# A change to a kernel

A Trainium2 kernel in raw Bass. Each change is traced through the code before it is run; then its result is given, and at the end why.

## The inputs

From the reference program:

~~~python
D_MODEL = 1024
BATCH = 1
SEQ = 128
DEPTH = 2
DEC_BATCH = 1
DEC_SEQ = 256
PAST_LEN = 128
GRID_W = 64
HEAD_DIM = 64
NA_HEADS = 6
NA_WIN_ROWS = 8
NA_WIN_COLS = 16
RET_HEADS = 6
RET_CHUNK = 128
DIFF_HEADS = 4
DIFF_D = 32
DIFF_DV = 64
NA_W = NA_HEADS * HEAD_DIM
RET_W = RET_HEADS * HEAD_DIM
DIFF_W = DIFF_HEADS * DIFF_DV
MIX_W = NA_W + RET_W + DIFF_W
IN_SPLITS = (NA_W, NA_W, NA_W, RET_W, RET_W, RET_W, RET_W, DIFF_W, DIFF_W, DIFF_W)
IN_COLS = sum(IN_SPLITS)
N_GROUPS = 4
EXPERTS_PER_GROUP = 8
N_EXPERTS = N_GROUPS * EXPERTS_PER_GROUP
TOP_K_IN_GROUP = 2
EXPERT_FF = 256
Q_BLOCK = 128
ROPE_BASE = 10000.0
LN_EPS = 1e-5
NEG_INF = -1e30
ALPHA = (2.0 * DEPTH) ** 0.25
BETA = (8.0 * DEPTH) ** -0.25
kernel_name = 'hybrid_na_retention_diffattn_hmoe_flow_step'
~~~

The reference program's inputs, by name, type and shape:

~~~text
x_prompt: float32 [1, 128, 1024]
x_sample: float32 [1, 256, 1024]
c: float32 [1, 1024]
cache_na_k: float32 [1, 2, 128, 6, 64]
cache_na_v: float32 [1, 2, 128, 6, 64]
state_ret: float32 [1, 2, 2, 6, 64, 64]
cache_diff_k: float32 [1, 2, 128, 4, 64]
cache_diff_v: float32 [1, 2, 128, 4, 64]
c_ctx: float32 [1024]
w_mod: float32 [2, 1024, 6144]
b_mod: float32 [2, 6144]
w_in: float32 [2, 1024, 3456]
na_rel_bias: float32 [2, 6, 15, 31]
ret_decay: float32 [2, 2, 6]
ret_gn_w: float32 [2, 384]
ret_gn_b: float32 [2, 384]
diff_lambda: float32 [2, 4, 32]
diff_norm_w: float32 [2, 256]
w_out: float32 [2, 1024, 1024]
ln1_w: float32 [2, 1024]
ln1_b: float32 [2, 1024]
router_group: float32 [2, 1024, 4]
router_expert: float32 [2, 1024, 32]
exp_w_gate: float32 [2, 32, 1024, 256]
exp_w_up: float32 [2, 32, 1024, 256]
exp_w_down: float32 [2, 32, 256, 1024]
ln2_w: float32 [2, 1024]
ln2_b: float32 [2, 1024]
~~~

## The kernel

This version passes the check below. Parts that the changes do not touch are left out, as marked.

~~~python
import math
from collections import deque
from contextlib import ExitStack
import numpy as np
import concourse.bass as bass
from concourse import mybir
F32 = mybir.dt.float32
I32 = mybir.dt.int32
U32 = mybir.dt.uint32
ALU = mybir.AluOpType
ACT = mybir.ActivationFunctionType
AX = mybir.AxisListType
P = 128
D = 1024
DEPTH = 2
CTX = 128
LAT = 256
TOKENS = CTX + LAT
TILES = TOKENS // P
CH = D // P
GRID_W = 64
HD = 64
# ... lines 23 to 25 left out
RET_HEADS = 6
DIFF_HEADS = 4
DIFF_D = 32
NA_W = NA_HEADS * HD
# ... lines 30 to 32 left out
GROUPS = 4
PER_GROUP = 8
EXPERTS = GROUPS * PER_GROUP
# ... lines 36 to 38 left out
NEG_INF = -1e30
ALPHA = (2.0 * DEPTH) ** 0.25
# ... lines 41 to 43 left out
SLOTS = 64
ROUNDS_MAX = TOKENS // SLOTS
PAIRS = EXPERTS // 2
GPAIRS = PER_GROUP // 2
# ... lines 48 to 50 left out
ROWS = 1 + 2 * TOKENS
RING = 12
UNIT = 2048
UCOL = UNIT // CH
MOD_W = UNIT
# ... lines 56 to 60 left out
assert sum(w for _, w in WIN) == IN_COLS
# ... lines 62 to 64 left out
EXTRA = 2
PLACES = RING + EXTRA
# ... lines 67 to 82 left out
NKC = PN + 3 * PN_W
ARENA = NKC + NA_W
C_NV, C_RK, C_RV, C_RG, C_DQ, C_DK, C_DV = 0, 384, 768, 1152, 1536, 1792, 2048
C_NAO, C_RETO, C_DIFFO = C_DK, C_RK, C_DQ
MIXT = 3072
LNW, LNB = 5120, 12288
# ... lines 89 to 96 stand in the diff
K_COS = K_IOTA + SLOTS
K_SIN = K_COS + 64
# ... lines 99 to 102 left out
K_SEL = K_J + 1
K_TB4 = K_SEL + 8
K_TB32 = K_TB4 + GROUPS
K_ROW = K_TB32 + EXPERTS
K_EMPTY = K_ROW + TILES
K_THR = K_EMPTY + 1
K_MHALF = K_THR + ROUNDS_MAX
K_TOK = K_MHALF + 3
K_CODE = K_TOK + TILES
K_16 = K_CODE + OVER_CODES
K_COLS = K_16 + ROUNDS_MAX - 2
# ... lines 114 to 126 left out
        for a, at in enumerate((pos // GRID_W, pos % GRID_W)):
# ... lines 128 to 218 left out
JOBS, DRAIN, BANK, FRONT = front_order()
# ... lines 220 to 235 left out
def loads_of(l):
# ... lines 237 to 239 left out
    loads += [("wout", u) for u in range(OUT_UNITS)] + [("rows", n) for n in ROW_FILLS]
    return loads + early_units(l + 1) + USE_ORDER
def releases_of(l):
    gone = early_units(0) if l == 0 else []
# ... lines 244 to 250 stand in the diff
    free = deque((p, None) for p in range(RING))
    for l in range(DEPTH):
        gone = deque(releases_of(l))
        for unit in loads_of(l):
# ... lines 255 to 257 left out
            place, before = free.popleft()
            count[place] += unit[0] != "rows"
            spots[l, unit] = (place, count[place], before)
        left = [(spots[l, u][0], (l, u)) for u in gone if spots[l, u][0] < RING]
        assert len(left) == RING
        items.append(left[:PAIR_UNITS])
        free = deque(left[PAIR_UNITS:] + [(p, (l, ("item", m))) for m, (p, _) in enumerate(items[l])])
# ... lines 265 to 270 stand in the diff
def col_of_win(u):
    c = WIN[u][0]
# ... lines 273 to 275 left out
        self.sem, self.step, self.start = sem, step, start
    def at(self, i, k):
        return i * self.step + (k + self.start)
class Chain:
    def __init__(self, eng, signal, i):
        self.eng, self.links, self.i, self.n = eng, signal, i, 0
    def link(self, ins, wait=lambda eng, signal, value: eng.wait_ge(signal.sem, value)):
        self.n += 1
        ins.then_inc(self.links.sem, 1)
        wait(self.eng, self.links, self.links.at(self.i, self.n))
def build(nc, x_prompt, x_sample, c, cache_na_k, cache_na_v, state_ret, cache_diff_k, cache_diff_v, c_ctx,
# ... lines 287 to 290 left out
    rows = nc.dram_tensor("expert_rows", (ROWS, D), F32).ap()
    h2d = nc.dram_tensor("token_rows", (1 + TOKENS, D), F32).ap()
    modd = nc.dram_tensor("mod_rows", (DEPTH, MOD_BLOCKS - 1, 2, MOD_W), F32).ap()
    toeplitz = nc.dram_tensor("toeplitz", (DEPTH, 2, GRID_W, NA_HEADS * 6 * GRID_W), F32).ap()
    with ExitStack() as ctx:
        def sb(name, shape, dt=F32):
            return ctx.enter_context(nc.sbuf_tensor(name, shape, dt))
        def signal(name, step=0, start=0):
            s = Signal(ctx.enter_context(nc.semaphore(name)), step, start)
            if start:
                started.append(s)
            return s
        started = []
        ring = sb("ring", [P, RING, UNIT])
        arena = sb("arena", [P, ARENA])
        x = sb("x", [P, TILES, D])
        kc = sb("kc", [P, K_COLS])
# ... lines 308 to 334 left out
        ln_s = sb("ln_s", [P, TILES, 20])
        ocount = sb("ocount", [1, DEPTH + 1], I32)
        items = sb("items", [1, DEPTH * ITEMS_MAX], I32)
        ps = ctx.enter_context(nc.psum_tensor("ps", [P, 8, 512], F32))
        ident = kc[:, K_ID:K_ID + P]
        ones = kc[:, K_ONE:K_ONE + P]
        def at(base, *dims):
            n = math.prod(dims)
            v = arena[:, base:base + n]
            if len(dims) == 2:
                return v.rearrange("p (a b) -> p a b", a=dims[0])
            if len(dims) == 3:
                return v.rearrange("p (a b c) -> p a b c", a=dims[0], b=dims[1])
            return v
# ... lines 349 to 369 left out
        h2, h2T = at(H2, TILES, D), at(H2T, CH, TOKENS)
        xr = [at(XR + D * i, D) for i in range(2)]
        xgT = [at(XGT + D * i, CH, P) for i in range(2)]
        gsel = at(GSEL, TILES, PER_GROUP, SLOTS)
        osel = at(GSEL, TILES, 2, SLOTS)
        sil = [at(HIDDEN + FF * i, FF) for i in range(2)]
        hid = [at(HIDDEN + 2 * FF + FF * i, FF) for i in range(2)]
        hidT = [at(HIDDEN + 4 * FF + FF * i, 2, P) for i in range(2)]
        yb = [at(YB + D * i, D) for i in range(2)]
        gath = [at(i, 2, D) for i in GATH]
# ... lines 380 to 386 stand in the diff
        tab = route(TILES, PAIRS, 4)
        idxf = route(PAIRS * 2)
        idxu = route(PAIRS * 2).bitcast(U32)
        oidxf = route(2)
        oidxu = route(2).bitcast(U32)
        logit = route(TILES, GROUPS + EXPERTS)
        gst = route(8, TILES)
        goh = route(TILES, GROUPS)
        gtmp = route(TILES, GROUPS)
        em = route(TILES, EXPERTS)
        et = route(TILES, EXPERTS)
# ... lines 398 to 403 stand in the diff
        found = route(ITEMS_MAX)
        later = route(ITEMS_MAX)
        steps = route(ITEMS_MAX, ROUNDS_MAX - 2)
        shift = route(ITEMS_MAX)
# ... lines 408 to 448 left out
        head_ready, head_done = signal("head_ready", N_ATT), signal("head_done", N_ATT)
        mixT_ready = signal("mixT_ready", 2 * TILES)
# ... lines 451 to 468 stand in the diff
        gate_ready, up_ready = signal("gate_ready", PAIRS, start=1), signal("up_ready", PAIRS, start=1)
        silu_done, hid_ready = signal("silu_done", PAIRS), signal("hid_ready", PAIRS, start=1)
# ... lines 471 to 485 left out
        dve_link = signal("dve_link", DVE_LINKS)
# ... lines 487 to 489 left out
        def wait_alone(eng, signal, value):
            eng.wait_ge(signal.sem, value)
            eng.sem_inc(passed.sem, 1)
# ... lines 493 to 502 left out
        def full(eng, l, unit):
            place, nth, _ = SPOT[l, unit]
            eng.wait_ge(ring_full[place].sem, 16 * nth)
        def wait_released(eng, l, unit):
            kind, *what = unit
            if kind == "early":
                eng.wait_ge(early_ready.sem, early_ready.at(what[0], what[1] + 1))
            elif kind in ("win", "mod"):
                eng.wait_ge(job_ready.sem, job_ready.at(l, LAST_JOB[unit] + 1))
            elif kind == "wout" and what[0] < OUT_UNITS - 1:
                eng.wait_ge(wout_used.sem, wout_used.at(l, what[0] + 1))
            elif kind == "wout":
                eng.wait_ge(y_ready.sem, y_ready.at(l, TILES))
            elif kind == "rows":
                done = {"gate1": gated, "ln1": ln1_done}.get(what[0], h2_ready)
# ... lines 518 to 524 stand in the diff
            else:
                wait_alone(eng, down_ready, down_ready.at(l, PAIRS))
                eng.wait_ge(o_down.sem, o_down.at(items_before(eng, l + 1), 0))
        def wait_drained(eng, l, *whose):
            for e, done in (("act", job_act), ("dve", job_dve)):
                own = [DRAINED[e][j] for j in whose if DRAIN[j] == e]
                if own:
                    eng.wait_ge(done.sem, done.at(l, max(own)))
# ... lines 533 to 535 left out
        def _(sp):
# ... lines 537 to 540 left out
            sp.dma_start(kc[:, :], shape_k).then_inc(const_in.sem, 16)
            sp.dma_start(brow[:, :], b_mod.rearrange("l (r n) -> (l r) n", n=256)).then_inc(const_in.sem, 16)
            sp.dma_start(x[:, 0, :], x_prompt.rearrange("o p d -> (o p) d")).then_inc(x_in[0].sem, 16)
            def load_rows(l, name):
                before = SPOT[l, ("rows", name)][2]
                wait_released(sp, *before)
                for k in range(2):
                    if name == "ln1":
                        src = (ln1_w, ln1_b)[k][l:l + 1]
                    else:
                        b = 1 if name in ROWS_LATE[1] else 2
                        c0 = D * ROWS_LATE[b].index(name)
                        src = modd[l, b - 1, k:k + 1, c0:c0 + D]
                    sp.dma_start(row_tile(l, name, k), src.to_broadcast([P, D])).then_inc(rows_in.sem, 16)
# ... lines 555 to 560 left out
            def load_gate2(l):
                sp.wait_ge(negmax_ready.sem, negmax_ready.at(l, N_ATT))
                for k in range(2):
                    sp.dma_start(gate2[k], modd[l, 1, k:k + 1, D:2 * D].to_broadcast([P, D])).then_inc(gate2_in.sem, 16)
            def small_loads(l):
                n = [0]
                def load(dst, src):
                    n[0] += 1
                    sp.dma_start(dst, src).then_inc(small_in.sem, 16)
                sp.wait_ge(logits_ready.sem, logits_ready.at(l, 0))
# ... lines 571 to 595 left out
            def load(l, unit):
                place, _, before = SPOT[l, unit]
# ... lines 598 to 600 left out
                if kind == "early" or kind == "mod":
                    layer, b, ch = (what[0], 0, what[1]) if kind == "early" else (l, *what)
                    dst = places_of_unit[place]
                    src = w_mod[layer, :, b * MOD_W:(b + 1) * MOD_W].rearrange("(p c) n -> p c n", p=P)[:, ch, :]
                elif kind == "win":
                    c, w = WIN[what[0]]
                    dst = places_of_unit[place].rearrange("p (c n) -> p c n", c=CH)[:, :, 0:w]
                    src = w_in[l, :, c:c + w].rearrange("(p c) n -> p c n", p=P)
                elif kind == "wout":
                    c = what[0] * UCOL
                    dst = places_of_unit[place].rearrange("p (c n) -> p c n", c=CH)
                    src = w_out[l, :, c:c + UCOL].rearrange("(c p) n -> p c n", p=P)
                else:
                    pair, part, which = what
                    dst, src = places_of_unit[place], expert_unit(l, 2 * pair + which, part)
                sp.dma_start(dst, src).then_inc(ring_full[place].sem, 16)
            def expert_unit(l, e, kind):
                w = (exp_w_gate, exp_w_up, exp_w_down)[kind]
                src = w.rearrange("l e (p c) n -> (l e) p (c n)", p=P)[bass.ds(l * EXPERTS + e, 1)]
# ... lines 620 to 672 left out
        def _(pe):
# ... lines 674 to 781 left out
            def ret_out(l, t):
# ... lines 783 to 787 left out
                for h in range(RET_HEADS):
                    cols = slice(h * HD, (h + 1) * HD)
# ... lines 790 to 831 left out
            def values(l, u):
# ... lines 833 to 839 left out
                cols = slice(h * HD, (h + 1) * HD)
# ... lines 841 to 863 left out
            def out_proj(l, t):
# ... lines 865 to 867 left out
                for u in range(OUT_UNITS):
# ... lines 869 to 875 left out
                    if t == TILES - 1 and u < OUT_UNITS - 1:
                        mm.then_inc(wout_used.sem, 1)
                mm.then_inc(y_ready.sem, 1)
            def rows_logits(l, t):
                pe.wait_ge(h2_ready.sem, h2_ready.at(l, t + 1))
                if t == 0:
                    pe.wait_ge(mixT_act.sem, mixT_act.at(l, 2 * TILES))
                else:
                    pe.wait_ge(h2T_act.sem, h2T_act.at(l, 2 * t))
                for b in range(2):
# ... lines 886 to 910 stand in the diff
                    e = 2 * (i % GPAIRS)
                    for j in range(TILES):
                        mm = pe.matmul(ps[:, IDX_BANK[k], 2 * e:2 * e + 4],
                                       gsel[:, j, e:e + 2, :].rearrange("p e s -> p (e s)"),
                                       tab[:, j, i, :], start=(j == 0), stop=(j == TILES - 1))
                mm.then_inc(idx_ready.sem, 1)
# ... lines 917 to 920 left out
            def rows_T(l, i, b):
                if b == 0:
                    pe.wait_ge(xr_in[i % 2].sem, xr_in[i % 2].at(l, 16 * (i // 2 + 1)))
                    pe.wait_ge(idx_known.sem, idx_known.at(l, min((i + 1) // GPAIRS + 2, n_steps)))
# ... lines 925 to 929 left out
            def hidden(l, i, kind):
# ... lines 931 to 937 left out
                for ch in range(CH):
                    for w in range(2):
                        weights = place_of(l, ("pair", i, kind, w))
# ... lines 941 to 951 left out
            def down(l, i):
# ... lines 953 to 957 left out
                for n in range(2):
                    for j in range(2):
                        for w in range(2):
                            weights = place_of(l, ("pair", i, 2, w))
                            mm = pe.matmul(ps[64 * w:64 * w + 64, 5 + n, :],
                                           hidT[i % 2][:, j, 64 * w:64 * w + 64],
                                           weights[:, j * D + n * 512:j * D + (n + 1) * 512],
# ... lines 965 to 971 stand in the diff
                for i in range(PAIRS):
                    hidden(l, i, 0)
# ... lines 974 to 984 left out
            def item(l, o0, i):
# ... lines 986 to 999 left out
                for kind, done in ((0, o_gate), (1, o_up)):
# ... lines 1001 to 1008 left out
                    mm.then_inc(done.sem, 1)
# ... lines 1010 to 1028 left out
            for l in range(DEPTH):
# ... lines 1030 to 1056 left out
                if l + 1 < DEPTH:
                    early_mods(l + 1, 0, 4)
                out_proj(l, 2)
# ... lines 1060 to 1069 stand in the diff
                o0 = items_before(pe, l)
                with pe.If(o1 > o0):
                    with pe.Fori(o0, o1) as i:
# ... lines 1073 to 1091 left out
        def bank_4(b):
            return ps[:, b, :].rearrange("p (a t) -> p a t", a=4)
        def job_view(j, n, dst):
            src = ps[:, BANK[j], 0:n]
            return src.rearrange("p (a b) -> p a b", b=P) if len(dst.shape) == 3 else src
        @block.scalar
        def _(act):
# ... lines 1099 to 1102 left out
            def tables(l, part):
                if part == 0:
                    act.wait_ge(lg_a.sem, lg_a.at(l, 1))
                    act.activation(lg[:, 1], lg[:, 0], ACT.Exp, scale=-1.0).then_inc(lg_b.sem, 1)
                    act.wait_ge(lg_b.sem, lg_b.at(l, 1))
                    act.activation(lg[:, 2], lg[:, 1], ACT.Ln, bias=ones[:, 0:1]).then_inc(lg_b.sem, 1)
# ... lines 1109 to 1119 left out
                elif part == 2:
                    act.wait_ge(dec_exponent.sem, dec_exponent.at(l, 1))
                    act.activation(decay[:, :, :], decay[:, :, :], ACT.Exp).then_inc(tables_ready.sem, 1)
            def drain_job(l, j):
# ... lines 1124 to 1130 left out
                elif kind == "xT":
                    if what == 0 and where == 0:
                        act.wait_ge(early_done.sem, early_done.at(l, 2))
                    k, cols = min(what, 1), slice(what * P, (what + 1) * P)
# ... lines 1135 to 1146 left out
            def early_columns(l):
                act.wait_ge(early_ready.sem, early_ready.at(l, CH + 1))
                cols = ps[:, 1, 0:4 * CH].rearrange("p (c s k) -> p s c k", s=2, k=2)
# ... lines 1150 to 1184 left out
            def copy_rows_T(l, i):
                act.wait_ge(xt_ready.sem, xt_ready.at(l, 2 * i + 1))
                act.activation(xgT[i % 2][:, 0:4, :].rearrange("p a b -> p (a b)"), ps[:, 7, :], ACT.Copy)\
                    .then_inc(xt_act.sem, 1)
# ... lines 1189 to 1213 left out
            for l in range(DEPTH):
# ... lines 1215 to 1217 left out
                for kind, i in FRONT:
# ... lines 1219 to 1227 left out
                    elif kind == "lambda":
                        act.wait_ge(lam_dot.sem, lam_dot.at(l, 1))
                        act.activation(lam[:, 2:4], lam[:, 0:2], ACT.Exp).then_inc(lam_exp.sem, 1)
# ... lines 1231 to 1241 left out
                for t in range(TILES):
                    act.wait_ge(h2_ready.sem, h2_ready.at(l, t + 1))
# ... lines 1244 to 1250 stand in the diff
                    if t == 1 and l + 1 < DEPTH:
                        early_rows(l + 1)
# ... lines 1253 to 1260 stand in the diff
                    silu(l, i)
                    if i + 1 < PAIRS:
                        copy_rows_T(l, i + 1)
# ... lines 1264 to 1266 left out
                    if i == 1:
                        act.wait_ge(h2_stored.sem, h2_stored.at(l, h2_stored.step))
                        act.dma_start(lnw, ln2_w[one].to_broadcast([P, D])).then_inc(ln2_in.sem, 16)
                        act.dma_start(lnb, ln2_b[one].to_broadcast([P, D])).then_inc(ln2_in.sem, 16)
# ... lines 1271 to 1287 left out
        def _(dve):
# ... lines 1289 to 1293 left out
            def drain_job(l, j):
# ... lines 1295 to 1301 left out
                if kind == "xT":
                    k, cols = min(what, 1), slice(what * P, (what + 1) * P)
# ... lines 1304 to 1311 left out
            def lambdas(l, chain):
                dve.wait_ge(small_in.sem, small_in.at(l, small_in.step))
                chain.link(dve.tensor_tensor(lamt[:, :, :], lamp[:, 0::2, :], lamp[:, 1::2, :], ALU.mult))
                dve.tensor_reduce(lam[:, 0:2], lamt[:, :, :], AX.X, ALU.add).then_inc(lam_dot.sem, 1)
                dve.wait_ge(lam_exp.sem, lam_exp.at(l, 1))
                chain.link(dve.tensor_tensor(lam[:, 4:5], lam[:, 3:4], lam[:, 2:3], ALU.subtract))
                dve.tensor_tensor(lam[:, 4:5], lam[:, 4:5], lamk[:, 0:1], ALU.subtract).then_inc(lam_ready.sem, 1)
# ... lines 1319 to 1338 left out
            def rotate(l, t, chain):
# ... lines 1340 to 1346 left out
                for xx in range(2):
                    src = halves[:, :, 1 - xx, :].rearrange("p (g a) d -> p g a d", a=2)
                    dst = swh[:, :, xx, :].rearrange("p (g a) d -> p g a d", a=2)
                    tab = sin[:, :, xx, :].unsqueeze(1).to_broadcast([P, 16, 2, 8])
# ... lines 1351 to 1357 left out
            def over(v, n):
                return v.unsqueeze(2).to_broadcast([P, v.shape[1], n])
# ... lines 1360 to 1386 left out
            def add_up(l, t, chain):
# ... lines 1388 to 1401 left out
                sums, mean = (norm_s[:, i, t * RET_HEADS:(t + 1) * RET_HEADS] for i in range(2))
# ... lines 1403 to 1459 left out
            def diff_moments(l, chain):
                for t in range(TILES):
                    o = pn[:, t, C_DIFFO:C_DIFFO + DIFF_W]
                    chain.link(dve.tensor_tensor(sq_d, o, o, ALU.mult))
                    chain.link(dve.tensor_reduce(diff_s[:, 0, t * DIFF_HEADS:(t + 1) * DIFF_HEADS],
                                                 heads(sq_d), AX.X, ALU.add))
                dve.tensor_scalar(diff_s[:, 1, :], diff_s[:, 0, :], 1.0 / HD, LN_EPS, ALU.mult, ALU.add)\
                    .then_inc(diff_var.sem, 1)
# ... lines 1468 to 1473 stand in the diff
            def normalise(l, t, chain):
                xt = x[:, t, :]
                if t == 0:
                    dve.wait_ge(ln2_in.sem, ln2_in.at(l, ln2_in.step))
                chain.link(dve.scalar_tensor_tensor(xt, xt, ln_s[:, t, 12:13], lnw, ALU.subtract, ALU.mult))
                dve.wait_ge(rstd2.sem, rstd2.at(l, t + 1))
                dve.scalar_tensor_tensor(xt, xt, ln_s[:, t, 15:16], lnb, ALU.mult, ALU.add).then_inc(ln2_done.sem, 1)
# ... lines 1481 to 1548 stand in the diff
                chain.link(dve.tensor_tensor(codes.rearrange(rp, i=PAIRS),
                                             pmax.unsqueeze(1).to_broadcast([P, ROUNDS_MAX - 1, PAIRS]),
                                             over(thr, PAIRS), ALU.is_gt))
                chain.link(dve.tensor_tensor(codes, codes, kc[:, K_CODE:K_CODE + OVER_CODES], ALU.mult), wait_alone)
# ... lines 1553 to 1570 left out
            def select(l, k):
                a, b = IDX_STEPS[k]
                n, e = 2 * (b - a), 2 * (a % GPAIRS)
                if a >= GPAIRS:
                    dve.wait_ge(idx_ready.sem, idx_ready.at(l, k))
                for j in range(TILES):
                    ins = dve.tensor_tensor(gsel[:, j, e:e + n, :], over(rankm[:, j, 2 * a:2 * b], SLOTS),
                                            kc[:, K_IOTA:K_IOTA + SLOTS].unsqueeze(1).to_broadcast([P, n, SLOTS]),
                                            ALU.is_equal)
                ins.then_inc(gsel_ready.sem, 1)
            def halves(bank, first, n, w):
                return slice(64 * w, 64 * w + 64), ps[64 * w:64 * w + 64, bank, 4 * first + w:4 * (first + n):2]
            def indices(l, k):
                a, b = IDX_STEPS[k]
                dve.wait_ge(idx_ready.sem, idx_ready.at(l, k + 1))
                cols = slice(2 * a, 2 * b)
                for w in range(2):
                    hp, src = halves(IDX_BANK[k], a % GPAIRS, b - a, w)
                    ins = dve.tensor_scalar(idxf[hp, cols], src, 0.5, kc[hp, K_EMPTY:K_EMPTY + 1], ALU.is_lt, ALU.mult)
                ins.then_inc(idx_link.sem, 1)
                dve.wait_ge(idx_link.sem, idx_link.at(l, k + 1))
                for w in range(2):
                    hp, src = halves(IDX_BANK[k], a % GPAIRS, b - a, w)
                    ins = dve.tensor_tensor(idxu[hp, cols], idxf[hp, cols], src, ALU.add)
                ins.then_inc(idx_known.sem, 1)
            def copy_rows_T(l, i):
                dve.wait_ge(xt_ready.sem, xt_ready.at(l, 2 * i + 2))
                dve.tensor_copy(xgT[i % 2][:, 4:8, :].rearrange("p a b -> p (a b)"), ps[:, 7, :]).then_inc(xt_dve.sem, 1)
# ... lines 1599 to 1610 left out
            def item(l, o0, i):
# ... lines 1612 to 1622 left out
                for w in range(2):
                    hp, src = halves(7, 0, 1, w)
# ... lines 1625 to 1627 left out
                for w in range(2):
                    hp, src = halves(7, 0, 1, w)
# ... lines 1630 to 1639 left out
            for l in range(DEPTH):
# ... lines 1641 to 1671 left out
                lnw1, lnb1 = (row_tile(l, "ln1", i) for i in range(2))
                for k in range(2):
                    scale2, shift2 = row_tile(l, "scale2", k), row_tile(l, "shift2", k)
                    chain.link(dve.scalar_tensor_tensor(z, scale2, 1.0, lnb1, ALU.add, ALU.mult))
                    chain.link(dve.tensor_tensor(shift2, shift2, z, ALU.add))
# ... lines 1677 to 1693 stand in the diff
                        copy_rows_T(l, i + 1)
                    if i:
                        rows_half(l, i - 1)
                    if i % GPAIRS == 0 and i // GPAIRS + 1 < GROUPS:
# ... lines 1698 to 1720 left out
        def _(pool):
# ... lines 1722 to 1748 left out
            def store(dst, src, done):
                pool.dma_start(dst, src).then_inc(done.sem, 16)
            def power(dst, src, n):
                return pool.tensor_tensor(dst, src, kc[:, K_MHALF:K_MHALF + 1].to_broadcast([P, n]), ALU.pow)
            def fetch(l, i):
# ... lines 1754 to 1756 left out
                pool.indirect_dma_start(xr[i % 2], None, h2d, bass.IndirectOffsetOnAxis(ap=idxu[:, 2 * i + 1:2 * i + 2], axis=0),
                                        bounds_check=TOKENS, oob_is_err=False).then_inc(xr_in[i % 2].sem, 16)
# ... lines 1759 to 1764 left out
            def item(l, i):
                wait_alone(pool, o_known, o_known.at(i, 1))
                wait_alone(pool, xt_ready, xt_ready.at(l, 2 * PAIRS))
                pool.indirect_dma_start(xr[0], None, h2d, bass.IndirectOffsetOnAxis(ap=oidxu[:, 1:2], axis=0),
                                        bounds_check=TOKENS, oob_is_err=False).then_inc(o_xr_in.sem, 16)
# ... lines 1770 to 1775 left out
            for l in range(DEPTH):
# ... lines 1777 to 1803 left out
                for t in range(TILES):
# ... lines 1805 to 1810 left out
                    chain.link(pool.tensor_tensor(
                        rh, rh, norm_s[:, 3, own].unsqueeze(2).to_broadcast([P, RET_HEADS, HD]), ALU.mult))
                    chain.link(pool.tensor_tensor(r, r, gnw[:, :], ALU.mult))
                    chain.link(pool.tensor_tensor(r, r, gnb[:, :], ALU.add))
                    pool.tensor_tensor(r, r, pn[:, t, C_RG:C_RG + RET_W], ALU.mult).then_inc(ret_normed.sem, 1)
# ... lines 1816 to 1822 stand in the diff
                for i in range(4):
                    fetch(l, i)
# ... lines 1825 to 1833 left out
                        item(l, i)
                for t in range(TILES):
# ... lines 1836 to 1842 stand in the diff
        'w_out', 'ln1_w', 'ln1_b', 'router_group', 'router_expert', 'exp_w_gate', 'exp_w_up', 'exp_w_down',
        'ln2_w', 'ln2_b']
# ... lines 1845 to 1862 left out
~~~

## The check

Each version is built for the chip and then run in the instruction-level simulator with its race detector on. The run must end, and the outputs must be finite and agree with the reference within bounds. A version can fail by a data race, a semaphore race, a deadlock, NaN or inf, wrong values, a read of memory that it has not written, or a refusal by the build. The simulator fills memory that was never written with NaN and refuses most reads of bytes that still belong to an earlier tile. The race detector takes semaphore waits and drains, with what follows from them, as order. Queue order serves between TensorE's matmuls and transposes, except in the row-tile case below; on another engine it does not order a compute instruction's write after an earlier compute instruction's read, whatever the distance. It also counts as data races, when nothing orders them, two engines on one PSUM bank and 32-partition quadrant, reads included; two matmuls from different row tiles of one tiling mode into one bank and quadrant; and two Pool instructions in which different Q7 cores both read or both write the same 16 partitions, the cores being counted from each operand's start partition. A wait on an engine's compute instruction covers its earlier compute instructions. Most reads of SBUF or PSUM bytes last written under another tensor's name are refused, padding included.

## Change 1, to the kernel above

~~~diff
--- before.py
+++ after.py
@@ -89,8 +89,8 @@
 Z = 6144
 H2, H2T, XR, XGT = 10240, 7168, 6144, 8192
 PLACE_12, PLACE_13 = 3072, 10240
-GSEL, HIDDEN, YB = 1536, 0, 13312
-ROUTE = 15360
+GSEL, HIDDEN = 1536, 0
+ROUTE, YB = 13312, 14768
 GATH = (6144, 8192, 3072)
 K_ID, K_TRI, K_ONE, K_A, K_B = 0, 128, 256, 384, 512
 K_IOTA = 640
@@ -244,7 +244,7 @@
     gone += sorted(LAST_JOB, key=lambda u: LAST_JOB[u])
     then = early_units(l + 1)
     gone += then[:4] + [("wout", u) for u in range(OUT_UNITS)] + [("rows", "gate1")] + then[4:]
-    gone += [("rows", n) for n in ("shift2", "scale2", "ln1")] + [("arena", p) for p in range(RING, PLACES)]
+    gone += [("rows", n) for n in ("shift2", "scale2")] + [("arena", p) for p in range(RING, PLACES)] + [("rows", "ln1")]
     return gone + USE_ORDER
 def places_of_loads():
     spots, items, count = {}, [], [0] * PLACES
@@ -265,6 +265,7 @@
     return spots, items
 SPOT, ITEM_SPOT = places_of_loads()
 IDX_STEPS = [(0, 1), (1, GPAIRS)] + [(GPAIRS * g, GPAIRS * (g + 1)) for g in range(1, GROUPS)]
+RANK_BANK = (2, 5, 3, 4)
 IDX_BANK = (6, 7, 7, 7, 7)
 def keys_of(tile):
     return P if tile == 0 else LAT + P
@@ -380,7 +381,7 @@
         def route(*dims):
             v = at(ROUTE + route.used, *dims)
             route.used += math.prod(dims)
-            assert ROUTE + route.used <= ARENA
+            assert ROUTE + route.used <= YB
             return v
         route.used = 0
         wts = route(2, TILES)
@@ -398,6 +399,7 @@
         oh = route(2, TILES, EXPERTS)
         mcount = route(TILES, EXPERTS)
         rankm = route(TILES, EXPERTS)
+        before = route(TILES, EXPERTS)
         pmax = route(PAIRS)
         codes = route(OVER_CODES)
         codes2 = route(OVER_CODES)
@@ -451,18 +453,19 @@
         mixT_act = signal("mixT_act", 2 * TILES)
         y_ready = signal("y_ready", TILES)
         wout_used = signal("wout_used", OUT_UNITS - 1)
-        gated = signal("gated", TILES)
+        gated, half_gated = signal("gated", TILES), signal("half_gated", 1)
         var1, rstd1 = signal("var1", TILES), signal("rstd1", TILES)
         ln1_done, h2_ready = signal("ln1_done", TILES), signal("h2_ready", TILES)
         h2T_ready = signal("h2T_ready", 2 * TILES)
-        h2T_act, h2T_dve = signal("h2T_act", 2 * TILES - 1), signal("h2T_dve", 1)
-        logits_ready = signal("logits_ready", 1, start=1)
-        gexp_in, gexp_done = signal("gexp_in", 2), signal("gexp_done", 2)
-        chosen, ranks_ready = signal("chosen", 1), signal("ranks_ready", 1)
+        h2T_act = signal("h2T_act", 2 * TILES)
+        logits_ready, logits_copied = signal("logits_ready", TILES, start=1), signal("logits_copied", TILES)
+        gexp_in, gexp_done = signal("gexp_in", 1), signal("gexp_done", 1)
+        chosen, ranks_ready = signal("chosen", TILES), signal("ranks_ready", TILES + 1)
+        pair0_marked = signal("pair0_marked", TILES)
         items_known = signal("items_known", 1)
         xr_zeroed = signal("xr_zeroed", 1)
         n_steps = len(IDX_STEPS)
-        gsel_ready = signal("gsel_ready", n_steps)
+        gsel_ready = signal("gsel_ready", n_steps - 1)
         idx_ready, idx_link, idx_known = signal("idx_ready", n_steps), signal("idx_link", n_steps), signal("idx_known", n_steps)
         xt_ready = signal("xt_ready", 2 * PAIRS)
         xt_act, xt_dve = signal("xt_act", PAIRS), signal("xt_dve", PAIRS)
@@ -518,7 +521,7 @@
                 eng.wait_ge(done.sem, done.at(l, TILES))
             elif kind == "arena":
                 wait_alone(eng, h2_stored, h2_stored.at(l, h2_stored.step))
-                wait_alone(eng, logits_ready, logits_ready.at(l, 1))
+                wait_alone(eng, logits_ready, logits_ready.at(l, TILES))
             elif kind == "pair":
                 done = (gate_ready, up_ready, down_ready)[what[1]]
                 eng.wait_ge(done.sem, done.at(l, what[0] + 1))
@@ -886,25 +889,36 @@
                     for i in range(4):
                         mm = pe.transpose(ps[:, 6 + b, i * P:(i + 1) * P], h2[:, t, 4 * b + i::CH], ident)
                     mm.then_inc(h2T_ready.sem, 1)
-                pe.wait_ge(h2T_act.sem, h2T_act.at(l, min(2 * t + 2, 2 * TILES - 1)))
-                if t == TILES - 1:
-                    pe.wait_ge(h2T_dve.sem, h2T_dve.at(l, 1))
+                pe.wait_ge(h2T_act.sem, h2T_act.at(l, 2 * t + 2))
+                if t:
+                    pe.wait_ge(logits_copied.sem, logits_copied.at(l, t))
                 for ch in range(CH):
                     mm = pe.matmul(ps[:, 0, t * 64:t * 64 + GROUPS + EXPERTS], h2T[:, ch, t * P:(t + 1) * P],
                                    rw[:, ch, :], start=(ch == 0), stop=(ch == CH - 1))
-                if t == TILES - 1:
-                    mm.then_inc(logits_ready.sem, 1)
-            def ranks(l):
-                pe.wait_ge(chosen.sem, chosen.at(l, 1))
-                for t in range(TILES + 1):
-                    lhs = [ones] * min(t, TILES) + ([kc[:, K_TRI:K_TRI + P]] if t < TILES else [])
-                    for i, m in enumerate(lhs):
-                        mm = pe.matmul(ps[:, 3, t * EXPERTS:(t + 1) * EXPERTS], m, mcount[:, i, :],
-                                       start=(i == 0), stop=(i == len(lhs) - 1))
-                mm.then_inc(ranks_ready.sem, 1)
+                mm.then_inc(logits_ready.sem, 1)
+            def rank_products(l, t, first):
+                out = ps[:, RANK_BANK[t], t * EXPERTS:(t + 1) * EXPERTS]
+                if first and t:
+                    pe.wait_ge(chosen.sem, chosen.at(l, t))
+                    pe.matmul(out, ones, before[:, t, :], start=True, stop=False)
+                if not first or not t:
+                    pe.wait_ge(chosen.sem, chosen.at(l, t + 1))
+                    pe.matmul(out, kc[:, K_TRI:K_TRI + P], mcount[:, t, :], start=(t == 0), stop=True)\
+                        .then_inc(ranks_ready.sem, 1)
+            def totals(l):
+                out = ps[:, RANK_BANK[TILES], 0:EXPERTS]
+                pe.matmul(out, ones, before[:, TILES - 1, :], start=True, stop=False)
+                pe.matmul(out, ones, mcount[:, TILES - 1, :], start=False, stop=True).then_inc(ranks_ready.sem, 1)
+            def first_places(l, tiles):
+                for j in tiles:
+                    pe.wait_ge(pair0_marked.sem, pair0_marked.at(l, j + 1))
+                    mm = pe.matmul(ps[:, IDX_BANK[0], 0:4], gsel[:, j, 0:2, :].rearrange("p e s -> p (e s)"),
+                                   tab[:, j, 0, :], start=(j == 0), stop=(j == TILES - 1))
+                if j == TILES - 1:
+                    mm.then_inc(idx_ready.sem, 1)
             def places_of(l, k):
                 a, b = IDX_STEPS[k]
-                pe.wait_ge(gsel_ready.sem, gsel_ready.at(l, k + 1))
+                pe.wait_ge(gsel_ready.sem, gsel_ready.at(l, k))
                 if a >= GPAIRS:
                     pe.wait_ge(xt_dve.sem, xt_dve.at(l, a - 1))
                 for i in range(a, b):
@@ -965,7 +979,6 @@
                                            start=(j == 0), stop=(j == 1))
                 mm.then_inc(down_ready.sem, 1)
             def experts(l):
-                places_of(l, 0)
                 places_of(l, 1)
                 rows_T(l, 0, 0)
                 rows_T(l, 0, 1)
@@ -1060,10 +1073,17 @@
                 rows_logits(l, 1)
                 if l + 1 < DEPTH:
                     early_mods(l + 1, 4, CH)
+                rank_products(l, 0, True)
                 rows_logits(l, 2)
                 if l + 1 < DEPTH:
                     early_columns(l + 1)
-                ranks(l)
+                rank_products(l, 1, True)
+                rank_products(l, 1, False)
+                rank_products(l, 2, True)
+                first_places(l, (0, 1))
+                rank_products(l, 2, False)
+                first_places(l, (2,))
+                totals(l)
                 experts(l)
                 wait_alone(pe, items_known, items_known.at(l, 1))
                 o1 = items_before(pe, l + 1)
@@ -1244,7 +1264,7 @@
                     if t == 0:
                         act.dma_start(h2d[0:1], h2[0:1, 0, :]).then_inc(h2_stored.sem, 16)
                     act.dma_start(h2d[1 + t * P:1 + (t + 1) * P], h2[:, t, :]).then_inc(h2_stored.sem, 16)
-                    for b in range(1 if t == TILES - 1 else 2):
+                    for b in range(2):
                         act.wait_ge(h2T_ready.sem, h2T_ready.at(l, 2 * t + b + 1))
                         act.activation(h2T[:, 4 * b:4 * b + 4, t * P:(t + 1) * P], bank_4(6 + b), ACT.Copy)\
                             .then_inc(h2T_act.sem, 1)
@@ -1253,8 +1273,7 @@
                 if l + 1 < DEPTH:
                     early_columns(l + 1)
                 act.wait_ge(gexp_in.sem, gexp_in.at(l, 1))
-                act.activation(gtmp, gtmp, ACT.Exp).then_inc(gexp_done.sem, 1)
-                act.wait_ge(gexp_in.sem, gexp_in.at(l, 2))
+                act.activation(gtmp, gtmp, ACT.Exp)
                 act.activation(gst[:, 4, :], gst[:, 4, :], ACT.Exp).then_inc(gexp_done.sem, 1)
                 copy_rows_T(l, 0)
                 for i in range(PAIRS):
@@ -1468,6 +1487,8 @@
             def moments(t, chain, var):
                 for i in range(2):
                     ins = dve.bn_stats(ln_s[:, t, 6 * i:6 * i + 6], x[:, t, 512 * i:512 * i + 512])
+                spread(t, chain, var, ins)
+            def spread(t, chain, var, ins):
                 chain.link(ins, wait_alone)
                 chain.link(dve.bn_aggr(ln_s[:, t, 12:14], ln_s[:, t, 0:12]))
                 dve.tensor_scalar(ln_s[:, t, 14:15], ln_s[:, t, 13:14], LN_EPS, None, ALU.add).then_inc(var.sem, 1)
@@ -1481,68 +1502,85 @@
             def mixed_rows(l, t, chain):
                 k = min(t, 1)
                 gate1, scale2, shift2 = (row_tile(l, name, k) for name in ("gate1", "scale2", "shift2"))
+                mean, rstd = ln_s[:, t, 12:13], ln_s[:, t, 15:16]
+                xt = x[:, t, :]
+                if t < TILES - 1:
+                    dve.wait_ge(y_ready.sem, y_ready.at(l, t + 1))
+                    dve.tensor_tensor(z.rearrange("p (a b) -> p a b", a=2), ps[:, 2 * t:2 * t + 2, :],
+                                      gate1.rearrange("p (a b) -> p a b", a=2), ALU.mult).then_inc(gated.sem, 1)
+                    dve.wait_ge(gated.sem, gated.at(l, t + 1))
+                    chain.link(dve.scalar_tensor_tensor(xt, xt, ALPHA, z, ALU.mult, ALU.add))
+                    moments(t, chain, var1)
+                else:
+                    for h, (produced, value, done) in enumerate(((wout_used, 2, half_gated), (y_ready, TILES, gated))):
+                        cols = slice(512 * h, 512 * h + 512)
+                        dve.wait_ge(produced.sem, produced.at(l, value))
+                        dve.tensor_tensor(z[:, cols], ps[:, 2 * t + h, :], gate1[:, cols], ALU.mult).then_inc(done.sem, 1)
+                        dve.wait_ge(done.sem, done.at(l, 1 if h == 0 else TILES))
+                        chain.link(dve.scalar_tensor_tensor(xt[:, cols], xt[:, cols], ALPHA, z[:, cols], ALU.mult, ALU.add))
+                        ins = dve.bn_stats(ln_s[:, t, 6 * h:6 * h + 6], xt[:, cols])
+                    spread(t, chain, var1, ins)
+                chain.link(dve.scalar_tensor_tensor(z, xt, mean, scale2, ALU.subtract, ALU.mult))
+                dve.wait_ge(rstd1.sem, rstd1.at(l, t + 1))
+                dve.scalar_tensor_tensor(h2[:, t, :], z, rstd, shift2, ALU.mult, ALU.add).then_inc(h2_ready.sem, 1)
+                if t < TILES - 1:
+                    ln1_rest(l, t, chain)
+            def ln1_rest(l, t, chain):
                 lnw1, lnb1 = (row_tile(l, "ln1", i) for i in range(2))
                 mean, rstd = ln_s[:, t, 12:13], ln_s[:, t, 15:16]
                 xt = x[:, t, :]
-                dve.wait_ge(y_ready.sem, y_ready.at(l, t + 1))
-                dve.tensor_tensor(z.rearrange("p (a b) -> p a b", a=2), ps[:, 2 * t:2 * t + 2, :],
-                                  gate1.rearrange("p (a b) -> p a b", a=2), ALU.mult).then_inc(gated.sem, 1)
-                dve.wait_ge(gated.sem, gated.at(l, t + 1))
-                chain.link(dve.scalar_tensor_tensor(xt, xt, ALPHA, z, ALU.mult, ALU.add))
-                moments(t, chain, var1)
-                chain.link(dve.scalar_tensor_tensor(z, xt, mean, scale2, ALU.subtract, ALU.mult))
-                dve.wait_ge(rstd1.sem, rstd1.at(l, t + 1))
-                dve.scalar_tensor_tensor(h2[:, t, :], z, rstd, shift2, ALU.mult, ALU.add).then_inc(h2_ready.sem, 1)
                 chain.link(dve.scalar_tensor_tensor(xt, xt, mean, lnw1, ALU.subtract, ALU.mult))
+                dve.scalar_tensor_tensor(xt, xt, rstd, lnb1, ALU.mult, ALU.add).then_inc(ln1_done.sem, 1)
+            def pick(src, weights, best, t, out, tmp, chain, n):
+                top, mark = gst[:, best, t:t + 1], gst[:, 7, t:t + 1]
+                chain.link(dve.tensor_reduce(top, src, AX.X, ALU.max))
+                chain.link(dve.scalar_tensor_tensor(tmp, src, top, kc[:, weights:weights + n], ALU.is_equal, ALU.mult))
+                chain.link(dve.tensor_reduce(mark, tmp, AX.X, ALU.max))
+                chain.link(dve.tensor_scalar(out, tmp, mark, None, ALU.is_equal))
+            def choose(l, t, chain):
+                groups, experts = logit[:, t, 0:GROUPS], logit[:, t, GROUPS:]
+                dve.wait_ge(logits_ready.sem, logits_ready.at(l, t + 1))
+                dve.tensor_copy(logit[:, t, :], ps[:, 0, t * 64:t * 64 + GROUPS + EXPERTS]).then_inc(logits_copied.sem, 1)
+                dve.wait_ge(logits_copied.sem, logits_copied.at(l, t + 1))
+                pick(groups, K_TB4, 0, t, goh[:, t, :], gtmp[:, t, :], chain, GROUPS)
+                chain.link(dve.tensor_scalar(goh[:, t, :], goh[:, t, :], -1.0, -NEG_INF, ALU.add, ALU.mult))
+                chain.link(dve.tensor_tensor(em[:, t, :].rearrange("p (g e) -> p g e", g=GROUPS),
+                                             experts.rearrange("p (g e) -> p g e", g=GROUPS),
+                                             over(goh[:, t, :], PER_GROUP), ALU.add))
+                pick(em[:, t, :], K_TB32, 1, t, oh[:, 0, t, :], et[:, t, :], chain, EXPERTS)
+                chain.link(dve.scalar_tensor_tensor(em[:, t, :], oh[:, 0, t, :], 2 * NEG_INF, em[:, t, :], ALU.mult, ALU.add))
+                pick(em[:, t, :], K_TB32, 2, t, oh[:, 1, t, :], et[:, t, :], chain, EXPERTS)
+                ins = dve.tensor_tensor(mcount[:, t, :], oh[:, 0, t, :], oh[:, 1, t, :], ALU.add)
+                if t < TILES - 1:
+                    chain.link(ins)
+                    ins = dve.tensor_tensor(before[:, t + 1, :], before[:, t, :], mcount[:, t, :], ALU.add) if t else                         dve.tensor_copy(before[:, 1, :], mcount[:, 0, :])
+                ins.then_inc(chosen.sem, 1)
+                dve.wait_ge(chosen.sem, chosen.at(l, t + 1))
                 if t == TILES - 1:
-                    dve.wait_ge(h2T_ready.sem, h2T_ready.at(l, 2 * TILES))
-                    dve.tensor_copy(h2T[:, 4:8, t * P:], bank_4(7)).then_inc(h2T_dve.sem, 1)
-                dve.scalar_tensor_tensor(xt, xt, rstd, lnb1, ALU.mult, ALU.add).then_inc(ln1_done.sem, 1)
-            def pick(src, weights, best, out, tmp, chain, groups_of):
-                w = kc[:, weights:weights + groups_of].unsqueeze(1).to_broadcast([P, TILES, groups_of])
-                chain.link(dve.tensor_reduce(gst[:, best, :], src, AX.X, ALU.max))
-                chain.link(dve.tensor_tensor(tmp, src, over(gst[:, best, :], groups_of), ALU.is_equal))
-                chain.link(dve.tensor_tensor(tmp, tmp, w, ALU.mult))
-                chain.link(dve.tensor_reduce(gst[:, 7, :], tmp, AX.X, ALU.max))
-                chain.link(dve.tensor_tensor(out, tmp, over(gst[:, 7, :], groups_of), ALU.is_equal))
-            def choose(l, chain):
-                dve.wait_ge(logits_ready.sem, logits_ready.at(l, 1))
-                chain.link(dve.tensor_copy(logit, ps[:, 0, 0:TILES * 64].rearrange("p (t e) -> p t e", t=TILES)
-                                           [:, :, 0:GROUPS + EXPERTS]))
-                pick(logit[:, :, 0:GROUPS], K_TB4, 0, goh, gtmp, chain, GROUPS)
-                dve.tensor_tensor(gtmp, logit[:, :, 0:GROUPS], over(gst[:, 0, :], GROUPS), ALU.subtract)\
-                    .then_inc(gexp_in.sem, 1)
-                chain.link(dve.tensor_scalar(goh, goh, -1.0, -NEG_INF, ALU.add, ALU.mult))
-                chain.link(dve.tensor_tensor(em.rearrange("p t (g e) -> p t g e", g=GROUPS),
-                                             logit[:, :, GROUPS:].rearrange("p t (g e) -> p t g e", g=GROUPS),
-                                             goh.unsqueeze(3).to_broadcast([P, TILES, GROUPS, PER_GROUP]), ALU.add))
-                pick(em, K_TB32, 1, oh[:, 0], et, chain, EXPERTS)
-                chain.link(dve.scalar_tensor_tensor(em, oh[:, 0], 2 * NEG_INF, em, ALU.mult, ALU.add))
-                pick(em, K_TB32, 2, oh[:, 1], et, chain, EXPERTS)
-                dve.tensor_tensor(mcount, oh[:, 0], oh[:, 1], ALU.add).then_inc(chosen.sem, 1)
+                    dve.tensor_tensor(gst[:, 4, :], gst[:, 2, :], gst[:, 1, :], ALU.subtract)
+                    dve.tensor_tensor(gtmp, logit[:, :, 0:GROUPS], over(gst[:, 0, :], GROUPS), ALU.subtract)                        .then_inc(gexp_in.sem, 1)
+                pw = "p (i w) -> p i w"
+                dve.scalar_tensor_tensor(tab[:, t, :, 0:2], mcount[:, t, :].rearrange(pw, w=2), kc[:, K_ROW + t:K_ROW + t + 1],
+                                         oh[:, 1, t, :].rearrange(pw, w=2), ALU.mult, ALU.add)
+                dve.tensor_scalar(tab[:, t, :, 2:4], mcount[:, t, :].rearrange(pw, w=2), kc[:, K_TOK + t:K_TOK + t + 1],
+                                  None, ALU.mult)
+                chain.link(dve.tensor_scalar(rankm[:, t, :], mcount[:, t, :], -2.0 * TOKENS, 2.0 * TOKENS, ALU.mult, ALU.add))
+            def mark_pair0(l, t, chain):
+                dve.wait_ge(ranks_ready.sem, ranks_ready.at(l, t + 1))
+                chain.link(dve.tensor_tensor(rankm[:, t, :], rankm[:, t, :], ps[:, RANK_BANK[t], t * EXPERTS:(t + 1) * EXPERTS], ALU.add))
+                dve.tensor_tensor(gsel[:, t, 0:2, :], over(rankm[:, t, 0:2], SLOTS),
+                                  kc[:, K_IOTA:K_IOTA + SLOTS].unsqueeze(1).to_broadcast([P, 2, SLOTS]), ALU.is_equal)\
+                    .then_inc(pair0_marked.sem, 1)
+            def weights(l, chain):
                 dve.wait_ge(gexp_done.sem, gexp_done.at(l, 1))
-                dve.tensor_tensor(gst[:, 4, :], gst[:, 2, :], gst[:, 1, :], ALU.subtract).then_inc(gexp_in.sem, 1)
                 chain.link(dve.tensor_reduce(gst[:, 3, :], gtmp, AX.X, ALU.add))
-                dve.wait_ge(gexp_done.sem, gexp_done.at(l, 2))
                 chain.link(dve.tensor_scalar(gst[:, 5, :], gst[:, 4, :], 1.0, None, ALU.add))
                 chain.link(dve.tensor_tensor(gst[:, 5, :], gst[:, 5, :], gst[:, 3, :], ALU.mult))
                 chain.link(dve.reciprocal(wts[:, 0, :], gst[:, 5, :]))
                 chain.link(dve.tensor_tensor(wts[:, 1, :], wts[:, 0, :], gst[:, 4, :], ALU.mult))
-            def places(l, chain):
-                dve.wait_ge(ranks_ready.sem, ranks_ready.at(l, 1))
-                ranks = ps[:, 3, 0:TILES * EXPERTS].rearrange("p (t e) -> p t e", t=TILES)
-                chain.link(dve.tensor_scalar(rankm, mcount, -2.0 * TOKENS, 2.0 * TOKENS, ALU.mult, ALU.add))
-                chain.link(dve.tensor_tensor(rankm, rankm, ranks, ALU.add))
-                pw = "p (i w) -> p i w"
-                for t in range(TILES):
-                    dve.scalar_tensor_tensor(tab[:, t, :, 0:2], mcount[:, t, :].rearrange(pw, w=2),
-                                             kc[:, K_ROW + t:K_ROW + t + 1],
-                                             oh[:, 1, t, :].rearrange(pw, w=2), ALU.mult, ALU.add)
-                    ins = dve.tensor_scalar(tab[:, t, :, 2:4], mcount[:, t, :].rearrange(pw, w=2),
-                                            kc[:, K_TOK + t:K_TOK + t + 1], None, ALU.mult)
-                chain.link(ins)
-                total = ps[:, 3, TILES * EXPERTS:(TILES + 1) * EXPERTS]
-                chain.link(dve.tensor_reduce(pmax, total.rearrange(pw, w=2), AX.X, ALU.max))
+            def most(l, chain):
+                dve.wait_ge(ranks_ready.sem, ranks_ready.at(l, TILES + 1))
+                chain.link(dve.tensor_reduce(pmax, ps[:, RANK_BANK[TILES], 0:EXPERTS].rearrange("p (i w) -> p i w", w=2), AX.X, ALU.max))
             def overflow(l, chain):
                 thr = kc[:, K_THR + 1:K_THR + ROUNDS_MAX]
                 rp = "p (r i) -> p r i"
@@ -1677,17 +1715,24 @@
                     ins = dve.scalar_tensor_tensor(scale2, scale2, 1.0, lnw1, ALU.add, ALU.mult)
                 ins.then_inc(rows_folded.sem, 1)
                 dve.wait_ge(rows_folded.sem, rows_folded.at(l, 1))
-                for t in range(TILES):
-                    mixed_rows(l, t, chain)
+                mixed_rows(l, 0, chain)
+                mixed_rows(l, 1, chain)
                 dve.wait_ge(results_out.sem, results_out.at(l, results_out.step))
-                choose(l, chain)
-                places(l, chain)
-                select(l, 0)
+                choose(l, 0, chain)
+                mixed_rows(l, 2, chain)
+                choose(l, 1, chain)
+                mark_pair0(l, 0, chain)
+                mark_pair0(l, 1, chain)
+                choose(l, 2, chain)
+                mark_pair0(l, 2, chain)
+                indices(l, 0)
                 select(l, 1)
-                indices(l, 0)
+                ln1_rest(l, 2, chain)
                 indices(l, 1)
+                copy_rows_T(l, 0)
+                most(l, chain)
                 overflow(l, chain)
-                copy_rows_T(l, 0)
+                weights(l, chain)
                 for i in range(PAIRS):
                     hidden(l, i)
                     if i + 1 < PAIRS:
@@ -1816,7 +1861,7 @@
                 for t in range(TILES):
                     pool.wait_ge(var1.sem, var1.at(l, t + 1))
                     power(ln_s[:, t, 15:16], ln_s[:, t, 14:15], 1).then_inc(rstd1.sem, 1)
-                wait_alone(pool, logits_ready, logits_ready.at(l, 1))
+                wait_alone(pool, logits_ready, logits_ready.at(l, TILES))
                 pool.memset(at(XR, 2 * D), 0.0).then_inc(xr_zeroed.sem, 1)
                 wait_alone(pool, xr_zeroed, xr_zeroed.at(l, 1))
                 wait_alone(pool, h2_stored, h2_stored.at(l, h2_stored.step))
@@ -1836,7 +1881,7 @@
                     pool.wait_ge(var2.sem, var2.at(l, t + 1))
                     power(ln_s[:, t, 15:16], ln_s[:, t, 14:15], 1).then_inc(rstd2.sem, 1)
                 assert chain.n == POOL_LINKS, chain.n
-DVE_LINKS = 197
+DVE_LINKS = 229
 POOL_LINKS = 19
 _INS = ['x_prompt', 'x_sample', 'c', 'cache_na_k', 'cache_na_v', 'state_ret', 'cache_diff_k', 'cache_diff_v', 'c_ctx',
         'w_mod', 'b_mod', 'w_in', 'na_rel_bias', 'ret_decay', 'ret_gn_w', 'ret_gn_b', 'diff_lambda', 'diff_norm_w',
~~~

### Trace

1. Hunks in order.
- `YB` moves to 14768 and `ROUTE` to 13312, with the assert bound now `YB`.
- Ring place releases: `("rows","ln1")` now follows the two arena places.
- `RANK_BANK = (2, 5, 3, 4)`, and a new route tile `before`.
- Signals: `half_gated`, `logits_copied` and `pair0_marked` are new. `h2T_dve` goes. `logits_ready`, `chosen`, `ranks_ready`, `gexp_*`, `gsel_ready` and `h2T_act` change step.
- Arena release waits for `logits_ready.at(l, TILES)`.
- PE: logits are signalled per tile; `rank_products`, `totals` and `first_places` are new.
- ACT: both halves of h2T for tile 2, and one gexp exchange.
- DVE: `spread`, split gating of tile 2, `ln1_rest`, per-tile `choose`, `mark_pair0`, `weights`, `most`, and a new order.
- Pool waits for `logits_ready.at(l, TILES)`. `DVE_LINKS` becomes 229.

2. Space. `yb` ends at 14768+2048 = 16816. `ARENA` is `NKC + NA_W`, whose `PN` is left out, so the total cannot be formed. The printed route tiles, including `before` (96), come to about 1270 plus 7*ITEMS_MAX, against 1456. No overrun can be shown.

3. Does the new `ROUTE` overwrite live front data? `choose(l, 0)` is its first writer. It follows the `results_out` wait and `logits_ready.at(l,1)`, and PE reached that only after `mixT_act.at(l, 2*TILES)` in `rows_logits(l,0)`. All mixing transposes are therefore done. At the layer's end `wts` (13312) is read no later than `lnb` (12288..13312), whose last read is already in the final `normalise`.

4. Ring order. The place of `ln1` now waits for `ln1_done.at(l,3)`, raised by `ln1_rest(l,2)` after `indices(l,0)` and `select(l,1)`. Those need ranks and first places, none of which reads an expert unit. SP sits behind DVE with no cycle.

5. `logits_ready` has step 3, start 1: at(0,0)=1 and at(1,0)=4, so `small_loads` still waits for all logits of the previous layer. PE raises 2, 3, 4 in layer 0, matching at(0,1..3). Bank 0: could the logits of tile 1 collide with DVE's copy of tile 0? `logits_copied.at(l, t)` is waited for t=1 and t=2. The copy waits on its own signal before `pick` reads it.

6. Is there a cycle between DVE and PE? DVE runs mixed 0, mixed 1, choose 0 (logits 1), mixed 2, choose 1 (logits 2), mark 0 (ranks 1), mark 1 (ranks 2), choose 2 (logits 3), mark 2 (ranks 3). PE runs logits 0 (its call is unprinted), early_mods, out_proj 2, logits 1 (copied 1), early_mods, rank 0 (chosen 1), logits 2 (h2 3, copied 2), rank 1 (chosen 1, 2), the first product of rank 2 (chosen 2), first places 0 and 1 (marked 2), the second product (chosen 3), first place 2 (marked 3), totals. Each wait names something earlier on the other side. The issuer of `results_out` is left out; no cycle through it is visible.

7. Tile 2 gating: `wout_used.at(l,2)` covers output units 0 and 1, which are columns 0..511, bank 4. PE may still write bank 5, a different bank. Half 1 waits for `y_ready` at 3. `half_gated` goes to l+1; `gated` reaches 3 per layer. Each half's x update is linked, and the linked last `bn_stats` covers the first.

8. z reuse: z (6144..7168) shares bytes with `xr[0]`. `ln1_rest` uses only `xt`, mean, rstd and the ln1 rows, so Pool's memset after `logits_ready` at 3 meets no z reader. Between tiles, the link inside `ln1_rest` covers the preceding z read.

9. Rank banks. Rank 0 writes bank 2 after `h2_ready` 2, when y1 has been read. Ranks 1 and 2 write 5 and 3, totals 4, all after `h2_ready` 3. `start=True` clears a whole bank's bits on the quadrants it writes, per the Trainium skill's PSUM page, but open groups lie in banks 3 and 6 only, never two in one. Sums: tile 1 is ones·before[1] + tri·mcount[1]; tile 2 uses before[2]=mcount[0]+mcount[1]; the total adds mcount[2]. These equal the removed sums.

10. Producers of `before`: `before[1]` is copied from linked `mcount[0]`, and its increment is chosen 1. `before[2]` comes under chosen 2. `before[0]` is never read, since t=0 takes the other branch.

11. `first_places` writes bank 6 after `h2T_act` at 6 in `rows_logits(l,2)`. Its start and stop flags span j=0..2, with `idx_ready` once, at j=2. `select` now runs for k=1..4, matching `gsel_ready` step 4 and `at(l, k)`. `select(l,1)` writes slots 2..7, disjoint from PE's 0:2.

12. Exponentials. `gst[:,4]` and `gtmp` are written, and the increment on the latter covers the former. ACT's second Exp increments and covers the first. `weights` waits at(l,1), and `gst[:,7]` is not involved. The `gexp_in` and `gexp_done` exchange has no dependency on ACT's later `copy_rows_T`.

13. Link count. Old: mixed rows 15, choose 24, places 4, giving 43. New: mixed 16 with `ln1_rest`, choose 17+17+16 = 50, marks 3, weights 5, most 1, giving 75. The difference of 32 equals 229-197.

14. Operands: `scalar_tensor_tensor` with a [P,1] `top` and a constant row is (src==top)*w, as before. `mark_pair0` and gating each have one PSUM input, within the VectorE limit the Trainium skill states on its PSUM page. By its VectorE page, the automatic DRAIN does not make a same-engine read after write safe; the links give a wait in `pick`, and the last `rankm` link covers both `tab` writes.

15. `most` reads bank 4 after `copy_rows_T(l,0)`, which releases PE's first `hidden`. Can `hidden` write bank 4? Its bank lines (931 to 951) are left out; `down` uses 5 and 6, rows 7. Two double-buffered outputs fit in 0..3, yet the printed text does not settle it. The ranks in banks 2, 3 and 5 are read before `indices(l,0)`, hence safely.

16. Every printed hazard closes. The riskiest new access is the late read of `RANK_BANK[TILES]`, bank 4: its producer is ordered by `ranks_ready.at(l, TILES + 1)`, while its next writer stands in unseen lines. The next riskiest, ROUTE over pn, closes by `mixT_act`. The forecast is a pass, with a bank 4 race as the alternative.

Verdict before the run: it passes the check (chance of passing: 73 in 100).

### Result

The version passed the check. It also gave the right result on a Trainium2 chip.

## Why change 1 passed

A near version failed with a data race:

~~~text
RaceCondition: Single-core race (core 0)
READ(arena) without proper synchronization with prior op WRITE(arena) which is DVE instruction #359, but this READ is only synchronized with DVE instructions through #358.
Prior Instruction I-7901 : DVE TensorTensor wait:S[chosen]>=2 out=[dt.float32@arena_set+14374:[[17152, 128], [1, 32]]] in=[dt.float32@arena_set+14342:[[17152, 128], [1, 32]], dt.float32@arena_set+14150:[[17152, 128], [1, 32]]] op=AluOpType.add  update:S[dve_link]++1
[cut]
~~~

From that version to this one:

~~~diff
--- before.py
+++ after.py
@@ -1551,16 +1551,13 @@
                 chain.link(dve.scalar_tensor_tensor(em[:, t, :], oh[:, 0, t, :], 2 * NEG_INF, em[:, t, :], ALU.mult, ALU.add))
                 pick(em[:, t, :], K_TB32, 2, t, oh[:, 1, t, :], et[:, t, :], chain, EXPERTS)
-                dve.tensor_tensor(mcount[:, t, :], oh[:, 0, t, :], oh[:, 1, t, :], ALU.add).then_inc(chosen.sem, 1)
-                dve.wait_ge(chosen.sem, chosen.at(l, t + 1))
-                if t == 0:
-                    ins = dve.tensor_copy(before[:, 1, :], mcount[:, 0, :])
-                elif t == 1:
-                    ins = dve.tensor_tensor(before[:, 2, :], before[:, 1, :], mcount[:, 1, :], ALU.add)
-                else:
-                    dve.tensor_tensor(gst[:, 4, :], gst[:, 2, :], gst[:, 1, :], ALU.subtract)
-                    dve.tensor_tensor(gtmp, logit[:, :, 0:GROUPS], over(gst[:, 0, :], GROUPS), ALU.subtract)\
-                        .then_inc(gexp_in.sem, 1)
+                ins = dve.tensor_tensor(mcount[:, t, :], oh[:, 0, t, :], oh[:, 1, t, :], ALU.add)
                 if t < TILES - 1:
                     chain.link(ins)
+                    ins = dve.tensor_tensor(before[:, t + 1, :], before[:, t, :], mcount[:, t, :], ALU.add) if t else                         dve.tensor_copy(before[:, 1, :], mcount[:, 0, :])
+                ins.then_inc(chosen.sem, 1)
+                dve.wait_ge(chosen.sem, chosen.at(l, t + 1))
+                if t == TILES - 1:
+                    dve.tensor_tensor(gst[:, 4, :], gst[:, 2, :], gst[:, 1, :], ALU.subtract)
+                    dve.tensor_tensor(gtmp, logit[:, :, 0:GROUPS], over(gst[:, 0, :], GROUPS), ALU.subtract)                        .then_inc(gexp_in.sem, 1)
                 pw = "p (i w) -> p i w"
                 dve.scalar_tensor_tensor(tab[:, t, :, 0:2], mcount[:, t, :].rearrange(pw, w=2), kc[:, K_ROW + t:K_ROW + t + 1],
~~~

The weakest place is the hand-over of `before` from DVE to PE. `rank_products(l, 2, True)` waits for `chosen.at(l, 2)` and then reads `before[:, 2, :]`. The passing code links the `mcount` add, writes `before[:, t + 1, :]`, and puts `ins.then_inc(chosen.sem, 1)` on that last instruction. The wait therefore covers `mcount` and, as an earlier instruction, everything before it.

The near version put the `chosen` increment on the `mcount` add itself. It wrote `before` afterwards with only a `dve_link` increment. The message shows this: the DVE TensorTensor waits for `S[chosen]>=2`, reads 14342 and 14150, writes 14374 and updates `dve_link`. Those addresses are `before[1]`, `mcount[1]` and `before[2]`. The reader was synchronised only through #358, one short of the write, #359. The reader is likely PE's `pe.matmul(out, ones, before[:, t, :], ...)` at t=2, since the message does not name it.

The deciding rule is the check's: a wait on an engine's compute instruction covers that instruction and its earlier compute instructions, never a later one. The message confirms it.

The trace in hindsight. The forecast was right. Step 10 decided it, placing `before[1]` under chosen 1 and `before[2]` under chosen 2.

Step 9 is false in "open groups lie in banks 3 and 6 only": the two-matmul groups of rank 1 and of the totals also open, in banks 5 and 4. Its conclusion, "never two in one", holds.

Step 13 recounts correctly: 43 old links, 75 new, difference 32. In step 2 the printed tiles sum to 1270 plus 7*ITEMS_MAX, whose value is left out, against 1456.

Step 2 left `ARENA` open; the message's row of 17152 puts `yb`'s end, 16816, inside. Step 15's bank 4 doubt rested on left-out lines; the result settles it, as it does step 6's `results_out`.

To carry over. When a second tile is produced after the one whose completion a semaphore already announces, check that the increment sits on the last write that the waiting engine reads, or on a later compute instruction of the same engine.
